# A change to a kernel

A Trainium2 kernel in Tile. Each change is traced through the code before it is run; then its result is given, and at the end why.

## The inputs

From the reference program:

~~~python
D_MODEL = 2048
BATCH = 1
SEQ = 256
DEPTH = 1
N_MIXERS = 3
N_HEADS = 16
HEAD_DIM = D_MODEL // N_HEADS
D_FF = 4 * D_MODEL
CONV_WIDTH = 31
MOBA_BLOCK = 256
MOBA_TOPK = 3
MOBA_Q_CHUNK = 16
FOX_Q_BLOCK = 128
NORM_EPS = 1e-6
NEG_INF = -1e30
LAYER_MIXERS = tuple(i % N_MIXERS for i in range(DEPTH))
N_CONV = LAYER_MIXERS.count(0)
N_MOBA = LAYER_MIXERS.count(1)
N_FOX = LAYER_MIXERS.count(2)
kernel_name = 'hybrid_conv_moba_fox_decoder'
_drawn_inputs = setup_inputs
def setup_inputs(seed: int = 0) -> dict:
    key = jax.random.key(seed)
    ks = iter(jax.random.split(key, 32))
    d = D_MODEL
    sd = d ** -0.5
    return {
        'x': _normal(next(ks), (BATCH, SEQ, d), 1.0),
        'c': _normal(next(ks), (BATCH, d), 1.0),
        'norm1_g': 1.0 + _normal(next(ks), (DEPTH, d), 0.02),
        'norm2_g': 1.0 + _normal(next(ks), (DEPTH, d), 0.02),
        'mod_w': _normal(next(ks), (DEPTH, d, 6 * d), 0.5 * sd),
        'mod_b': _normal(next(ks), (DEPTH, 6 * d), 0.02),
        'mlp_w1': _normal(next(ks), (DEPTH, d, D_FF), sd),
        'mlp_w2': _normal(next(ks), (DEPTH, D_FF, d), D_FF ** -0.5),
        'conv_w_in': _normal(next(ks), (N_CONV, d, 2 * d), sd),
        'conv_b_in': _normal(next(ks), (N_CONV, 2 * d), 0.02),
        'conv_dw_w': _normal(next(ks), (N_CONV, CONV_WIDTH, d), CONV_WIDTH ** -0.5),
        'conv_dw_b': _normal(next(ks), (N_CONV, d), 0.02),
        'conv_ln_g': 1.0 + _normal(next(ks), (N_CONV, d), 0.02),
        'conv_ln_b': _normal(next(ks), (N_CONV, d), 0.02),
        'conv_w_out': _normal(next(ks), (N_CONV, d, d), sd),
        'conv_b_out': _normal(next(ks), (N_CONV, d), 0.02),
        'moba_w_qkv': _normal(next(ks), (N_MOBA, d, 3 * d), sd),
        'moba_q_g': 1.0 + _normal(next(ks), (N_MOBA, HEAD_DIM), 0.02),
        'moba_k_g': 1.0 + _normal(next(ks), (N_MOBA, HEAD_DIM), 0.02),
        'moba_w_o': _normal(next(ks), (N_MOBA, d, d), sd),
        'fox_w_in': _normal(next(ks), (N_FOX, d, 4 * d + N_HEADS), sd),
        'fox_b_f': 2.0 + _normal(next(ks), (N_FOX, N_HEADS), 0.5),
        'fox_q_g': 1.0 + _normal(next(ks), (N_FOX, HEAD_DIM), 0.02),
        'fox_k_g': 1.0 + _normal(next(ks), (N_FOX, HEAD_DIM), 0.02),
        'fox_w_o': _normal(next(ks), (N_FOX, d, d), sd),
    }
def setup_inputs(seed=0):
    import zlib
    import numpy as np
    out = dict(_drawn_inputs(seed))
    spreads = {}
    factors = {'norm1_g': 4.607,
     'norm2_g': 3.335,
     'conv_b_in': 4.783,
     'conv_ln_g': 4.246,
     'conv_ln_b': 4.767,
     'conv_b_out': 2.942,
     'conv_dw_b': 7.004}
    for name, (base, spread) in spreads.items():
        noise = np.random.default_rng([zlib.crc32(name.encode()), seed]).standard_normal(out[name].shape)
        drawn = base * np.exp(spread * noise) if base else spread * noise
        out[name] = jnp.asarray(drawn.astype(out[name].dtype))
    for name, factor in factors.items():
        out[name] = (out[name] * factor).astype(out[name].dtype)
    return out
~~~

## The kernel

This version passes the check below. Parts that the changes do not touch are left out, as marked.

~~~python
from contextlib import ExitStack
from functools import partial
from itertools import chain
import concourse.bass as bass
import concourse.tile as tile
from concourse import mybir
from concourse._compat import with_exitstack
F32 = mybir.dt.float32
F32R = mybir.dt.float32r
AF = mybir.ActivationFunctionType
ALU = mybir.AluOpType
PSUM = bass.MemoryType.PSUM
P = 128
T = 256
D = 2048
KT = D // P
FF = 4 * D
QUARTERS = FF // D
# ... lines 19 to 46 left out
SHIFT = 2
# ... lines 48 to 58 left out
UNSCALED = 2
K_OUTER = [("out", 0), ("up", 0, 1)]
SIDE = 14
SPLIT_LOADS = [("col", SC1 * KT + KT - 1), ("col", SH1 * KT + KT - 1), ("first", KT - 1)]
POOLED = [("out", i) for i in range(6)] + [("up", 0, 1), ("up", 0, 2)]
IN_PSUM = range(1, 6)
LATE_GATE = {("up", 0): [0, 0, 0, 1, 1, 1, 1, 0], ("down", 0): [1, 0, 0, 0, 0, 1, 1, 0], ("down", 1): [0, 2, 0, 2, 2, 3, 0, 0]}
SEVEN = (1, 2, 3)
SUMS_AT = (2, 1, 3, 4)
# ... lines 68 to 76 stand in the diff
    nc = tc.nc
    const = ctx.enter_context(tc.tile_pool(name="const", bufs=1))
    wts = ctx.enter_context(tc.tile_pool(name="wts", bufs=1))
    acts = ctx.enter_context(tc.tile_pool(name="acts", bufs=1))
    scratch = ctx.enter_context(tc.tile_pool(name="scratch", bufs=1, space=bass.MemoryType.DRAM))
    tmp = ctx.enter_context(tc.tile_pool(name="tmp", bufs=2))
    ps = ctx.enter_context(tc.tile_pool(name="ps", bufs=2, space=PSUM))
    v = const.tile([P, NVEC], F32, name="v")
    cond = const.tile([P, KT, P], F32, name="cond")
# ... lines 86 to 90 left out
        at = VEC[name] + j
# ... lines 92 to 111 left out
    for i in range(2):
        p = ps.tile([P, 2, 2 * T], F32, name="mm", bufs=2)
# ... lines 114 to 117 left out
    cb = cond.rearrange("p k n -> p (k n)")
    nc.scalar.activation(cz[:, :, 3], col("c", 0, KT), AF.Silu)
    state = {"used": 0}
    modc = const.tile([P, 6 * KT], F32, name="modc")
    for w in (SC1, G1, SC2, G2):
        nc.vector.tensor_scalar(col("modb", w * KT, KT), col("modb", w * KT, KT), 1.0, None, op0=ALU.add)
# ... lines 124 to 131 left out
    HALF = KT // 2
# ... lines 133 to 139 left out
    def source(key):
        kind = key[0]
        if kind == "mod":
            return mod_r[ROWS.index(key[1]), key[2]]
        if kind == "tile":
            return mod_t[TILES.index(key[1])]
        if kind == "col":
            return mod_c[COLS.index(key[1])]
        if kind == "first":
            return w_first[key[1]]
        if kind == "in":
            return w_in[key[1] + key[2] * KT]
        if kind == "out":
            return w_out[2 * key[1] + key[2]]
        if kind == "up":
            return w1[key[1], key[2], key[3]]
        if kind == "down":
            return w2[key[1], key[2], key[3]]
        if kind == "seven":
            return w1[key[1], PLAIN[key[2]], key[3]]
        if kind == "x":
# ... lines 161 to 164 left out
    def top_up():
        while todo and waiting[home(todo[0])] < room[home(todo[0])]:
            key = todo.pop(0)
# ... lines 168 to 171 left out
            elif tag == "first":
                raw[key] = start_pool.tile([P, 2 * HELD, P], F32, name="first", bufs=FIRST)
            elif tag == "x":
# ... lines 175 to 179 left out
            with tc.issue_after(state["load"].ins) if "load" in state else ExitStack():
# ... lines 181 to 186 left out
    def take(key, hold=False):
# ... lines 188 to 191 left out
        return raw.pop(key)
# ... lines 193 to 195 left out
    def split_w(key, engine, w=None):
        w = take(key) if w is None else w
        if key[:2] == ("up", 0) and key[2] < UNSCALED:
            shown[key] = w
        halves = []
        for h in range(2):
            ks = slice(h * HALF, (h + 1) * HALF)
            hi = wts.tile([P, HALF, P], F32R, name="hi", bufs=6)
            lo = wts.tile([P, HALF, P], F32R, name="lo", bufs=6)
            with tc.issue_after(state["silu"]) if key == ("out", 1, 1) else ExitStack():
                with tc.issue_after(state["part"]) if key[0] == "in" and "part" in state else ExitStack():
                    state["w_hi"] = nc.scalar.activation(hi, w[:, ks, :], AF.Copy).ins
            by = nc.vector if key == ("in", HELD, 0) and h == 0 else engine
            with tc.issue_after(state["e_end"]) if key[0] == "out" and engine is nc.vector else ExitStack():
                with tc.issue_after(state["part_sum"]) if key[0] == "in" and "part_sum" in state else ExitStack():
                    end = by.tensor_tensor(lo, w[:, ks, :], hi.bitcast(F32), op=ALU.subtract)
            if by is nc.gpsimd:
                state["pool"] = end.ins
            else:
                state["w_lo_of"] = state.get("w_lo_of", [end.ins])[-1:] + [end.ins]
                state["w_lo"] = end.ins
            halves.append((hi, lo))
        parts[key] = halves
    def split_act(dst, src, on_act=True):
# ... lines 220 to 223 left out
        state["lo_end"] = nc.vector.tensor_tensor(dst[:, :, T : 2 * T], src, dst[:, :, 0:T].bitcast(F32), op=ALU.subtract).ins
    def mm(p, c, key, acts_of, ks=range(KT), merged=False):
        halves = parts[key]
        for k in ks:
            hi, lo = halves[k // HALF]
            m = acts_of[k // 2][:, k % 2, :]
            if merged:
                out_p, begin, end = p[:, c, 0:T], k == 0, k == KT - 1
                w = hi[:, k % HALF, :]
                nc.tensor.matmul(out_p, w, m[:, 0:T], start=begin, stop=False)
                nc.tensor.matmul(out_p, w, m[:, T : 2 * T], start=False, stop=False)
                state["mm_end"] = nc.tensor.matmul(out_p, lo[:, k % HALF, :], m[:, 0:T], start=False, stop=end)
                continue
            nc.tensor.matmul(p[:, c, :], hi[:, k % HALF, :], m, start=(k == 0), stop=(k == KT - 1))
            state["mm_end"] = nc.tensor.matmul(
                p[:, c, T : 2 * T], lo[:, k % HALF, :], m[:, 0:T], start=False, stop=(k == KT - 1),
                skip_group_check=True,
            )
    def mm_pair(p, job, k2):
        for third in (False, True):
            for j in range(2):
                k = 2 * k2 + j
                m = hl[k2][:, j, :]
                for c in range(2):
                    hi, lo = [w[:, k % HALF, :] for w in parts[job + (c,)][k // HALF]]
                    out_p = p[:, c, 0:T]
                    if third:
                        state["mm_end"] = nc.tensor.matmul(out_p, hi, m[:, T : 2 * T], start=False, stop=k == KT - 1)
                    else:
# ... lines 253 to 267 stand in the diff
            steps = [(k, r) for r in sums for k in range(HALF)]
        for k, (t, cs, p) in steps:
            hi, lo = [w[:, 4 * (k % 2) : 4 * (k % 2) + 4, :].rearrange("p k n -> p (k n)")[:, cs]
# ... lines 271 to 281 stand in the diff
            for task in tasks.pop(state["job"], []):
                task()
    def behind(c):
        return tc.issue_after(state.pop("turn_end")) if c and "turn_end" in state else ExitStack()
    def split_seven(q, m):
        name = {1: "x", 5: "x", 6: "x", 4: "x", 7: "w", 3: "z", 2: "y"}[m]
        if m == 1:
            for n in "xw":
                for c in range(2):
# ... lines 291 to 295 left out
        for c in range(2):
            if m in PLUS:
                with tc.issue_after(state["w_lo_of"][c]):
                    nc.vector.tensor_tensor(chain[name, c], chain[name, c], chain[PLUS[m], c], op=ALU.add)
            if m in (6, 4):
                release()
        for c in range(2):
# ... lines 303 to 306 left out
            if c == 0:
                run_tasks()
    def last_tile(name):
        return ("down", QUARTERS - 1) + TILE_OF[name]
    def split_eight(m):
        name = OPERAND[m]
        for n in {1: "xw", 7: "z", 2: "y"}.get(m, ""):
            chain[n] = take(last_tile(n), True)
        if m in PLUS:
            with tc.issue_after(state["w_lo"]):
# ... lines 317 to 336 stand in the diff
    def four_sums(x0, x1):
        a, b, c, d = [two() for _ in range(4)]
        for dst, src in ((a, x0), (b, x1)):
            nc.vector.tensor_tensor(dst, src[:, :, 0:T].bitcast(F32), src[:, :, T : 2 * T].bitcast(F32), op=ALU.add)
        one, two_ = slice(0, P), slice(P, 2 * P)
        for dst, y0, y1 in (
            (c[:, :, one], a[:, :, two_], b[:, :, two_]), (d[:, :, one], a[:, :, one], c[:, :, one]),
            (c[:, :, two_], a[:, :, two_], a[:, :, one]), (d[:, :, two_], b[:, :, one], d[:, :, one]),
        ):
# ... lines 346 to 376 stand in the diff
                      for w in parts["seven", q, m, k // 4][k // 2 % 2]]
            if m in (1, 2, 4):
                at = k + (HALF if m != 1 else 0)
                t = P if m == 4 else 0
                p_hi, p_lo = [hl[at // 2][:, at % 2, n : n + P] for n in (t, T + t)]
            else:
                s = sums_of[{5: 0, 6: 1, 7: 2, 3: 3}[m]][k // 4].rearrange("p a (b n) -> p (a b) n", b=2)[:, k % 4, :]
                p_hi, p_lo = s[:, 0:P], s[:, P : 2 * P]
            begin, end = k == 0 and m not in (2, 3), k == HALF - 1
            nc.tensor.matmul(p, p_hi, hi, start=begin, stop=False, skip_group_check=True)
            nc.tensor.matmul(p, p_hi, lo, start=False, stop=False, skip_group_check=True)
            nc.tensor.matmul(p, p_lo, hi, start=False, stop=end, skip_group_check=True)
    def make_sums(k2):
        a, b, c, d = four_sums(hl[k2], hl[k2 + 4])
        for ms, src, hi in (((0, 2), c, a), ((1, 3), d, b)):
            nc.scalar.activation(hi.bitcast(F32R), src, AF.Copy)
            nc.vector.tensor_tensor(src.bitcast(F32R), src, hi, op=ALU.subtract)
            for j, m in enumerate(ms):
                for h, part in enumerate((hi, src)):
                    nc.sync.dma_start(kept[m, :, 2 * k2 : 2 * k2 + 2, h, :], part[:, :, P * j : P * j + P])
    def load_sum(m):
        sums_of[m] = []
        for h in range(2):
            s = mp.tile([P, 2, 2 * T], F32R, name="u2", bufs=HALF)
            with tc.issue_after(state["load"].ins) if m in (1, 3) else ExitStack():
# ... lines 402 to 405 left out
    def turn(k2):
        b = two()
        nc.vector.transpose(b.rearrange("p a t -> p (a t)"), pair_of(xs, k2).rearrange("p a t -> p (a t)"))
        nc.sync.dma_start(turned[2 * k2 : 2 * k2 + 2].rearrange("k p t -> p k t"), b)
    def turn_out(flat, t, p):
        b = two().rearrange("p a t -> p (a t)")
# ... lines 412 to 417 left out
    def turn_block(q, n, sums):
        flat = new_flat()
        for t, _, p in sums:
            turn_out(flat, t, p)
        square(q, n, turn_in(flat))
    def turn_in(flat):
        halves = [two() for _ in range(2)]
        for h, s in enumerate(halves):
# ... lines 426 to 430 left out
        return halves
    def square(q, n, halves):
        for h, s in enumerate(halves):
# ... lines 434 to 436 left out
            else:
                nc.vector.scalar_tensor_tensor(s, s, 0.0, s, op0=ALU.max, op1=ALU.mult)
            k2 = 2 * n + h
            u2[k2] = mp.tile([P, 2, 2 * T], F32R, name="u2", bufs=HALF)
            split_act(u2[k2], s)
    def fetch(n):
        pieces = []
        for t in range(2):
            b = two().rearrange("p a t -> p (a t)")
# ... lines 446 to 455 left out
    def mod_chunk(nb, kg, w=None):
# ... lines 457 to 459 left out
        begin, end = b == 0 and kg == 0, nb == ends[group[0]] and kg == 3
        if begin:
            mod_finish()
            row_ps.append(ps.tile([P, 512], F32, name="row", bufs=1))
        for k in range(4):
            state["row_end"] = nc.tensor.matmul(
                row_ps[0][32 * k : 32 * k + 32, :], cz[:, 4 * kg + k, 3 - b : 35 - b], w[:, 4 * k : 4 * k + 4, :],
                start=begin, stop=end,
            )
        if end:
            r = tmp.tile([P, 512], F32, name="rowsb", bufs=1)
            with urgent(), tc.issue_after(state["hi_end"]):
                nc.scalar.activation(r, row_ps.pop(), AF.Copy)
# ... lines 473 to 481 left out
    def shift_row(at, w):
        if at == 0:
            row_ps.append(ps.tile([P, 512], F32, name="row", bufs=1))
# ... lines 485 to 490 left out
    def fold_shift():
        n = 2 * UNSCALED
        r = tmp.tile([P, 512], F32, name="rowsb", bufs=1)
        p = ps.tile([P, 512], F32, name="row", bufs=1)
        with urgent():
            nc.scalar.activation(r[:, 0 : n * P], row_ps.pop()[:, 0 : n * P], AF.Copy)
# ... lines 497 to 499 left out
    def mod_bias(at, n, src):
        cs = slice(at, at + n)
        which, k = divmod(at, KT)
        if which in amps:
            g = col("n1g" if which == SC1 else "n2g", k, n)
            nc.vector.tensor_tensor(src, src, col("modb", at, n), op=ALU.add)
            nc.vector.tensor_tensor(amps[which][:, k : k + n], src, g, op=ALU.mult)
        else:
            return nc.vector.tensor_tensor(modc[:, cs], src, col("modb", at, n), op=ALU.add)
    def mod_finish():
        while pending:
            ats, nj, r = pending.pop(0)
            n = len(ats)
            p = ps.tile([P, 512], F32, name="row", bufs=1)
            with urgent():
# ... lines 515 to 518 left out
                for b, at in enumerate(ats):
                    some = len(TILES) if at == TILES[0] else nj
                    with tc.issue_after(state["lo_end"]) if "lo_end" in state else ExitStack():
                        mod_bias(at, some, p[:, 0 : nj * n].rearrange("p (j n) -> p n j", n=n)[:, b, 0:some])
    def mod_col_halves(at):
# ... lines 524 to 526 left out
        for h in range(2):
            ks = slice(h * HALF, (h + 1) * HALF)
            in_order(lambda: nc.vector.scalar_tensor_tensor(
                w[:, ks, :], w[:, ks, :], 1.0, cond[:, ks, :], op0=ALU.mult, op1=ALU.mult, accum_out=accs[h]
            ))
        in_order(lambda: nc.vector.scalar_tensor_tensor(
            accs[0], accs[0], other, col("modb", at), op0=ALU.add, op1=ALU.add
        ))
        if which in amps:
            in_order(lambda: nc.vector.tensor_tensor(amps[which][:, k : k + 1], accs[0], col("n1g", k), op=ALU.mult))
    def mod_col(at, w=None):
# ... lines 538 to 540 left out
        if which == SC2:
            return nc.vector.scalar_tensor_tensor(w, w, 1.0, cb, op0=ALU.mult, op1=ALU.mult, accum_out=acc)
        if which == SH2 and "cond" in state:
            n = HALF * P
            for half, total in zip(state["cond"], (acc, rest2[:, k : k + 1])):
                nc.vector.scalar_tensor_tensor(w[:, 0:n], w[:, 0:n], 1.0, half, op0=ALU.mult, op1=ALU.mult, accum_out=total)
                w = w[:, n:]
            return None
        with tc.issue_after(state["e_end"]) if "e_end" in state else ExitStack():
            end = nc.vector.scalar_tensor_tensor(w, w, 1.0, cb, op0=ALU.mult, op1=ALU.mult, accum_out=acc)
        if which in amps:
            return nc.vector.scalar_tensor_tensor(
                amps[which][:, k : k + 1], acc, col("modb", at), col("n1g", k), op0=ALU.add, op1=ALU.mult
            )
        return end if which == SH2 else mod_bias(at, 1, acc)
# ... lines 556 to 559 left out
    def mods(keys):
        for key in keys:
            if key[0] == "mod":
                mod_chunk(*key[1:])
            elif key[0] == "tile":
# ... lines 565 to 569 left out
    def column_sum(p, tiles, first=True, last=True):
        for i, s in enumerate(tiles):
            end = nc.tensor.matmul(p, ones, s, start=first and i == 0, stop=last and i == len(tiles) - 1).ins
        return end
    def inverse_root(ms, src, scale, r, then=None):
        w = two()
# ... lines 576 to 581 left out
        nc.vector.scalar_tensor_tensor(ms, src, EPS / scale, q, op0=ALU.add, op1=ALU.mult)
        nc.vector.scalar_tensor_tensor(r, ms, 3.0 / scale, guess, op0=ALU.subtract, op1=ALU.mult)
# ... lines 584 to 586 left out
    def ps_two():
        return ps.tile([P, 2, T], F32, name="acc", bufs=2)
    def two():
        return tmp.tile([P, 2, T], F32, name="two", bufs=6)
# ... lines 591 to 596 left out
    hl = [None] * HALF
    def new_hl(k2):
        hl[k2] = acts.tile([P, 2, 2 * T], F32R, name="hl", bufs=HALF)
        return hl[k2]
    def scaled(k2, r):
        n = two()
        nc.vector.tensor_tensor(n, pair_of(xs, k2), spread(r), op=ALU.mult)
# ... lines 604 to 618 left out
    jobs = [("in", i) for i in range(KT)] + [("out", i) for i in range(HALF)]
    for q in range(QUARTERS):
        if q in SEVEN:
            jobs += [("up", q) + m if isinstance(m, tuple) else ("seven", q, m) for m in SEVEN_JOBS]
        else:
            jobs += [("up", q, i) for i in range(HALF)]
        if q < QUARTERS - 1:
            jobs += [("down", q, i) for i in (0, 2, 1, 3, 4, 5, 6, 7)]
        else:
            jobs += [("eight",) + m if isinstance(m, tuple) else ("down", q, m) for m in LAST_JOBS]
    def by_tokens(job):
        return job[0] == "down" or job[0] == "up" and job[1:] not in ((0, 0), (0, 1))
    quota = {("in", i): n for i, n in enumerate(LATE_IN)}
    quota.update({("out", i): LATE_OUT[i] for i in range(HALF)})
    after = {}
    for job in jobs:
        n = quota.get(job, 0)
        after[job], late = late[:n], late[n:]
# ... lines 637 to 652 left out
    for n, job in enumerate(jobs):
# ... lines 654 to 683 left out
    def evac(p, cs=slice(0, 2), out=None):
# ... lines 685 to 691 left out
    p = ps.tile([P, 512], F32, name="small", bufs=1)
    for k2 in range(HALF):
# ... lines 694 to 705 left out
        p = ps.tile([P, 512], F32, name="row", bufs=1)
# ... lines 707 to 712 left out
    for _ in range(2):
        p = ps.tile([P, 2, 2 * T], F32, name="mm", bufs=2)
        held += [pair(p[:, n, :]) for n in range(2)]
    held += [ps.tile([P, 2, T], F32, name="acc", bufs=2) for _ in range(2)]
    held += [pair(ps.tile([P, 512], F32, name=name, bufs=1)) for name in ("small", "row")]
# ... lines 718 to 729 left out
    def last_half(w, h, engine_end):
        hi, lo = [wts.tile([P, HALF, P], F32R, name=name, bufs=6) for name in ("hi", "lo")]
        with tc.issue_after(engine_end):
            end = nc.scalar.activation(hi, w[:, h * HALF : (h + 1) * HALF, :], AF.Copy).ins
# ... lines 734 to 737 left out
        for h, (hi, lo) in enumerate(halves):
# ... lines 739 to 757 left out
    for k in range(KT):
# ... lines 759 to 762 left out
        if c == 0:
            n = two()
            in_order(lambda: nc.vector.tensor_tensor(n, pair_of(xs, k // 2), spread(r1), op=ALU.mult))
            h2 = two()
# ... lines 767 to 775 left out
        with tc.issue_after(state["hi_end"]) if last else ExitStack():
# ... lines 777 to 779 left out
        state["hi_end"] = nc.scalar.activation(hl[k // 2][:, c, 0:T], h, AF.Copy).ins
# ... lines 781 to 786 left out
    last_mm(hl[HALF - 1][:, 1, :], ((hi_a, lo_a), (hi_b, lo_b)))
# ... lines 788 to 801 left out
    def tap(out, acc, ct, j):
        s, w = tap_of(ct, j)
        if j == 0:
            end = nc.vector.tensor_scalar(out, s, w, col("dwb", ct), op0=ALU.mult, op1=ALU.add)
        elif acc is None and ct < UNSHIFTED:
            end = nc.vector.tensor_scalar(out, s, w, None, op0=ALU.mult)
        elif acc is None:
            end = nc.vector.scalar_tensor_tensor(out, s, w, state["small"][:, T : 2 * T], op0=ALU.mult, op1=ALU.add)
        else:
            end = nc.vector.scalar_tensor_tensor(out, s, w, acc, op0=ALU.mult, op1=ALU.add)
        state["tap"] = end.ins
    def join(out, acc, s):
        nc.vector.tensor_tensor(out, acc, s, op=ALU.add)
    def one_sum(ct):
        acc = ps_two()[:, 0, :]
# ... lines 817 to 819 left out
    def two_sums(ct):
        accs = [ps_two()[:, 0, :] for _ in range(2)]
# ... lines 822 to 828 left out
    def shared_taps(n):
        at, total = POOL_TILE, cv(POOL_TILE)
        slots = [cvs[3][:, m, :] for m in range(4)] + [cv(11)]
        slots += [cp.tile([P, T], F32, name="part", bufs=2) for _ in range(n - len(slots))]
        with urgent(), tc.issue_after(state["sg"].ins), tc.issue_after(state["pool"]):
# ... lines 834 to 839 left out
            for part in slots[:n]:
                state["part_sum"] = nc.gpsimd.tensor_tensor(total, total, part, op=ALU.add).ins
    def stream():
        for pair in PAIRS:
            for _ in zip(*[one_sum(ct) for ct in pair]):
# ... lines 845 to 849 left out
    def advance(n):
        for _ in range(n):
            next(conv_taps, None)
    def find_shift():
        state["small"] = ps.tile([P, 512], F32, name="small", bufs=1)
        p = state["small"][:, 0:T]
        end = column_sum(p, [cv(k) for k in range(SHIFT)])
        state["shift"] = cp.tile([P, T], F32, name="shift", bufs=1)
        for dst in (state["small"][:, T : 2 * T], state["shift"]):
            nc.scalar.activation(dst, p, AF.Copy, scale=-1.0 / (SHIFT * P))
        return end
    def add_shift(tiles, n):
        by = state["small"][:, None, T : 2 * T].to_broadcast([P, n, T])
        return nc.vector.tensor_tensor(tiles, tiles, by, op=ALU.add).ins
    def sum_round(pairs, first=False, last=()):
        for n, tiles in enumerate(zip(*pairs)):
            for m, t in enumerate(tiles):
                g = 2 * n + m
                state["stats_end"] = nc.tensor.matmul(
                    state["small"][32 * g : 32 * g + 32, 0:T], ones[:, 0:32], t, start=first, stop=m in last,
# ... lines 870 to 874 left out
    def fold_stats(sums):
        st = ps.tile([P, 2, 2 * T], F32, name="mm", bufs=2)
        for n in range(2):
            nc.tensor.matmul(st[:, n, 0:T], col("fold", n * P, P), sums, start=True, stop=False)
        return st
    def add_stats(st, pairs, last):
        for n, (d, q) in enumerate(pairs):
# ... lines 882 to 885 left out
    def copy_wide(ct, both=True):
        wides[ct] = cp.tile([P, 4, T + 28], F32, name="wide", bufs=2)
        for q in range(4):
            for g in range(4):
                dst = wides[ct][32 * q : 32 * q + 32, g, :]
                src = u[ct][32 * g : 32 * g + 32, q : q + T + 28]
                if both and g % 2 and g + q > 1:
# ... lines 893 to 896 left out
    def make_diag(ct):
        diags[ct] = cp.tile([P, 32, 32], F32, name="diag", bufs=2)
        at = PE_TILES.index(ct)
        with tc.issue_after(state["pool"]):
            nc.gpsimd.tensor_tensor(
# ... lines 902 to 904 left out
                op=ALU.mult,
            )
    def pe_conv(ct, sq=None):
        wide = wides.pop(ct)
        diag = diags.pop(ct)
        p = ps.tile([P, 2, 2 * T], F32, name="mm", bufs=2)[:, 0, 0:T] if sq is None else ps_two()[:, 0, :]
# ... lines 911 to 916 left out
        with urgent():
            if ct >= 14:
                state["cv_end"] = nc.vector.scalar_tensor_tensor(
                    cv(ct), p, col("dwb", ct), state["shift"], op0=ALU.add, op1=ALU.add
# ... lines 921 to 925 left out
    def gate(i, t2):
        sg = two()[:, 0, :]
        state["sg"] = nc.scalar.activation(sg, t2[:, 1, :], AF.Sigmoid, bias=col("b_in", KT + i))
        u[i] = ubufs[i % len(ubufs)]
        state["gated"] = nc.vector.scalar_tensor_tensor(
            u[i][:, PAD : PAD + T], t2[:, 0, :], col("b_in", i), sg, op0=ALU.add, op1=ALU.mult
        ).ins
        return sg
    def mix(ct):
        with tc.issue_after(find_shift()) if ct == SHIFT_AT else ExitStack():
            pe_conv(ct)
    with urgent():
        split_w(jobs[HELD] + (0,), nc.gpsimd)
# ... lines 939 to 943 left out
        with tc.issue_after(state["sg"].ins):
            split_w(jobs[HELD] + (1,), nc.gpsimd)
# ... lines 946 to 949 left out
    def at_job(at, f, *args):
        tasks.setdefault(at, []).append(partial(f, *args))
    def read_block(at, q, n, flat):
        with tc.issue_after(state["load"].ins) if n > 1 else ExitStack():
            halves = turn_in(flat)
        at_job(at, square, q, n, halves)
    def block_out(at, q, n, sums):
        flat = new_flat()
        for t, _, p in sums:
# ... lines 959 to 961 left out
        else:
            at_job(at + 1, read_block, at + 2, q, n, flat)
    def after_seven(at, q, m):
        if m == 6:
            nc.vector.tensor_tensor(kept_of[1], bank[6], kept_of[1], op=ALU.subtract)
            nc.vector.tensor_tensor(kept_of[7], bank[7], kept_of[1], op=ALU.add)
            nc.vector.tensor_tensor(kept_of[1], bank[3], kept_of[1], op=ALU.add)
            flats = kept_of["flats"] = [new_flat() for _ in range(2)]
            turn_out(flats[1], 0, kept_of[1])
            nc.vector.tensor_tensor(kept_of[5], kept_of[5], kept_of[7], op=ALU.add)
            turn_out(flats[1], 1, kept_of[5])
            at_job(at + 1, read_block, at + 3, q, 0, flats[1])
        if m == 2:
            turn_out(kept_of["flats"][0], 0, bank[2])
        if m == 4:
            nc.vector.tensor_tensor(kept_of[7], bank[4], kept_of[7], op=ALU.subtract)
            turn_out(kept_of["flats"][0], 1, kept_of[7])
            read_block(at + 2, q, 2, kept_of["flats"][0])
    def scale_y(s, at, piece):
        nc.vector.tensor_tensor(s, s, cb[:, at], op=ALU.mult)
        nc.vector.tensor_tensor(s, s, piece, op=ALU.add)
    tasks = {}
    state["job"] = KT + HALF - 2
    chain, sums_of, kept_of, last_sums = {}, {}, {}, {}
    for n, job in enumerate(jobs):
# ... lines 987 to 990 left out
        if n < len(jobs) - 1:
            splits(jobs[n + 1])
        for d, ahead, ms in ((2, ("seven", 1), (0, 2)), (1, ("seven", 7), (3,)), (1, ("up", 2), (1,))):
            if n < len(jobs) - d and jobs[n + d][::2] == ahead and jobs[n + d][1] in SEVEN:
# ... lines 995 to 1002 left out
        kind, i = job[0], job[-1]
        if kind == "seven":
            if i == 1:
                bank = {m: ps.tile([P, 512], F32, name=name, bufs=1) for m, name in ((1, "small"), (5, "row"))}
                bank.update({m: ps_two().rearrange("p a t -> p (a t)") for m in (6, 7)})
                bank.update({2: bank[1], 3: bank[5], 4: bank[7]})
                kept_of.update({1: tmp.tile([P, 512], F32, name="rowsb", bufs=1),
                                5: mp.tile([P, 512], F32, name="q5", bufs=1), 7: pad[:, 0:512]})
            mm_seven(bank[i], job[1], i)
            with urgent():
                if i in (1, 5):
                    nc.scalar.activation(kept_of[i], bank[i], AF.Copy)
            if i in (6, 2, 4):
                at_job(n + 1, after_seven, n + 1, job[1], i)
# ... lines 1017 to 1042 stand in the diff
            mm(p, 0, job + (0,), xa, range(SIDE))
            for at in range(2 * UNSCALED):
                shift_row(at, shown.pop(("up", 0, at // 2, at % 2)))
            fold_shift()
            mm(p, 0, job + (0,), xa, range(SIDE, KT))
            mm(p, 1, job + (1,), xa)
        elif job == ("out", 0):
            for k2 in range(HALF):
                with tc.issue_after(state["row_end"].ins) if k2 == 1 else ExitStack():
                    mm_pair(p, job, k2)
# ... lines 1053 to 1055 left out
        elif job in K_OUTER:
            for k2 in range(HALF):
                for c in range(2):
                    mm(p, c, job + (c,), xa if plain else hl, range(2 * k2, 2 * k2 + 2))
        elif kind == "in":
            rows = [key for key in after[job] if key[0] != "col"] if i < KT - 1 else []
            for c in range(2) if i < KT - 1 else (1, 0):
                for ks in (range(HALF), range(HALF, KT)):
                    with tc.issue_after(state.pop("rows_end")) if "rows_end" in state else ExitStack():
                        mm(p, c, job + (c,), hl, ks, i == KT - 1)
            if not CONV_AT.get(n):
                with tc.issue_after(state["mm_end"].ins):
# ... lines 1068 to 1074 stand in the diff
        with tc.issue_after(state["mm_end"].ins) if kind == "in" else ExitStack():
            mod_finish()
        if n == KT - 3:
            for key in cols_in:
                w = take(key)
                with tc.issue_after(state["tap"]):
                    state["col"] = mod_col(key[1], w).ins
        if n == KT - 2:
            scale_col(scales[0])
# ... lines 1084 to 1086 left out
        if kind == "in":
            with urgent(), tc.issue_after(state["col"]) if n >= KT - 3 else ExitStack():
# ... lines 1089 to 1093 left out
            if n == KT - 4:
                nc.gpsimd.tensor_tensor(cv(POOL_TILE), cv(POOL_TILE), state["shift"], op=ALU.add)
# ... lines 1096 to 1100 left out
            if n == KT - 1:
                state["e_end"] = nc.vector.tensor_tensor(cv(12), cv(12), state["shift"], op=ALU.add).ins
# ... lines 1103 to 1127 left out
            sq15 = two()
# ... lines 1129 to 1134 left out
            sums = two()[:, 0, :]
            with urgent(), tc.issue_after(state["conv_end"].ins):
                sum_round([(cv(k), sq[:, k - 12, :]) for k in (12, 13)], last=(1,))
                sum_round([(cv(14), sq[:, 2, :])], last=(0,))
                nc.scalar.activation(sums, state["small"][:, 0:T], AF.Copy)
# ... lines 1140 to 1144 left out
            with urgent(), tc.issue_after(state["row_end"].ins):
                st = fold_stats(sums)
# ... lines 1147 to 1163 left out
            nc.vector.tensor_tensor(gb, modc[:, G1 * KT : G1 * KT + KT], col("b_out", 0, KT), op=ALU.mult)
            with urgent():
                mu = cvp.tile([P, T], F32, name="mu")
                mu2 = cvp.tile([P, T], F32, name="mu2")
                factor = ps.tile([P, 512], F32, name="small", bufs=1)
# ... lines 1169 to 1171 left out
                nc.vector.scalar_tensor_tensor(ms, st[:, 1, 0:T], 1.0 / D, mu2, op0=ALU.mult, op1=ALU.subtract)
                r = inverse_root(ms, ms, 1.0, factor[:, 0:T], AF.Silu)
            for k2 in range(HALF):
                e = two()
                if k2 == 0:
                    with urgent():
                        nc.gpsimd.tensor_tensor(e, pair_of(cvs, 0), spread(mu), op=ALU.subtract)
                        new_hl(0)
                        f = [ps_two()[:, 0, :] for _ in range(2)]
                        for c in range(2):
                            nc.vector.tensor_tensor(e[:, c, :], e[:, c, :], r, op=ALU.mult)
                        for c in range(2):
                            with tc.issue_after(state["hi_end"]) if c else ExitStack():
                                nc.scalar.activation(f[c], e[:, c, :], AF.Silu, bias=col("lnb", c), scale=col("lng", c))
                            state["hi_end"] = nc.scalar.activation(hl[0][:, c, 0:T], f[c], AF.Copy).ins
                            nc.vector.tensor_tensor(
                                hl[0][:, c, T : 2 * T], f[c], hl[0][:, c, 0:T].bitcast(F32), op=ALU.subtract
                            )
                    continue
                f = ps_two()
                with urgent():
                    nc.gpsimd.tensor_tensor(e, pair_of(cvs, k2), spread(mu), op=ALU.subtract)
                    state["e_end"] = nc.vector.tensor_tensor(e, e, spread(r), op=ALU.mult).ins
# ... lines 1195 to 1207 left out
            mp = ctx.enter_context(tc.tile_pool(name="mlp", bufs=1, side="right"))
            u2 = [None] * HALF
            sums = {}
# ... lines 1211 to 1213 left out
        if kind == "out":
# ... lines 1215 to 1218 left out
            with urgent():
                for c in range(2):
                    k = 2 * i + c
                    with tc.issue_after(state["next_hi"]) if i == HALF - 2 else ExitStack():
                        nc.scalar.activation(t2[:, c, :], t2[:, c, :], AF.Identity, scale=mcol(G1, k), bias=gb[:, k : k + 1])
                nc.vector.tensor_tensor(xp, t2, xp, op=ALU.add)
            ss = two()
            nc.scalar.activation(ss, xp, AF.Square)
            if i == 0:
                nc.gpsimd.tensor_tensor(sqacc, ss[:, 0, :], ss[:, 1, :], op=ALU.add)
            elif i < HALF - 1:
                for c in range(2):
                    nc.gpsimd.tensor_tensor(sqacc, sqacc, ss[:, c, :], op=ALU.add)
            a = two()
# ... lines 1233 to 1237 left out
            xa[i] = mp.tile([P, 2, 2 * T], F32R, name="u2", bufs=HALF)
            split_act(xa[i], a)
            if i == IN_PSUM[0]:
                state["cond"] = []
                for h in range(2):
                    half = ps.tile([P, 2, 2 * T], F32, name="mm", bufs=2).rearrange("p a b -> p (a b)")
                    with tc.issue_after(state["silu"]):
                        nc.scalar.activation(half, cb[:, h * HALF * P : (h + 1) * HALF * P], AF.Copy)
# ... lines 1246 to 1251 left out
            if i == HALF - 1:
                mod_finish()
                cs = slice(SH2 * KT, SH2 * KT + KT)
                nc.vector.tensor_tensor(rest2, rest2, col("modb", SH2 * KT, KT), op=ALU.add)
                nc.vector.tensor_tensor(modc[:, cs], modc[:, cs], rest2, op=ALU.add)
                nc.scalar.activation(shz[:, :, 0], modc[:, SH2 * KT : SH2 * KT + KT], AF.Copy)
                sp = ps.tile([P, 512], F32, name="small", bufs=1)
# ... lines 1259 to 1261 left out
        elif kind == "up":
            if job[1:] == (0, 0):
                for k2 in range(HALF):
                    modulate(k2, scaled(k2, r2), SH2, SC2, ps_two())
            if plain:
                with urgent():
                    t2 = evac(p)
                    a = two()
                    nc.vector.tensor_tensor(t2, t2, spread(r2), op=ALU.mult)
                    for c in range(2):
                        at = 2 * i + c
                        nc.scalar.activation(t2[:, c, :], t2[:, c, :], AF.Relu, bias=shc[:, at : at + 1])
                    nc.vector.tensor_tensor(a, t2, t2, op=ALU.mult)
                u2[i] = mp.tile([P, 2, 2 * T], F32R, name="u2", bufs=HALF)
# ... lines 1276 to 1281 stand in the diff
            mods(after[job])
            if job[1] == 0:
                if i == 0:
                    turned = scratch.tile([KT, P, T], F32, name="turned")
                    y = xs.rearrange("p k t -> p (k t)").rearrange("p (b f) -> p b f", b=2)
                turn(i)
# ... lines 1288 to 1296 stand in the diff
                with tc.issue_after(state["w_lo"]):
                    make_sums(SUMS_AT.index(i))
            if job == ("down", 1, 5):
                gates = scratch.tile([1, D], F32, name="gates")
                with tc.issue_after(state["load"].ins):
                    nc.sync.dma_start(gates[0].rearrange("(k p) -> p k", p=P), modc[:, G2 * KT : G2 * KT + KT])
            if job == ("down", 1, 7):
                with tc.issue_after(state["load"].ins):
                    nc.sync.dma_start(cb, gates.to_broadcast([P, D]))
# ... lines 1306 to 1309 left out
                continue
            for t, cs, p in sums.pop((kind, i // 2)):
                at = slice(512 * (i // 2) + cs.start, 512 * (i // 2) + cs.stop)
                s = y[:, t, at]
                if job[1] == 0:
                    nc.scalar.activation(s, p, AF.Copy)
                elif job[1] < QUARTERS - 1:
                    state["drain"] = nc.vector.tensor_tensor(s, p, s, op=ALU.add).ins
                    if job[1] == 2 and i < HALF - 1:
# ... lines 1319 to 1330 stand in the diff
    import concourse.bacc as bacc
    from concourse.bass_utils import run_bass_kernel_spmd
    def cols(a):
        return np.asarray(a).reshape(-1, P).T
    def blocks(w):
        kk, n = w.shape
        return np.ascontiguousarray(w.reshape(kk // D, KT, P, n // P, P).transpose(3, 0, 2, 1, 4))
    dww = np.asarray(conv_dw_w)[0].reshape(TAPS, KT, P).transpose(2, 1, 0).reshape(P, KT * TAPS)
    taps = np.zeros((32, D), np.float32)
# ... lines 1340 to 1352 left out
    w2 = np.asarray(mlp_w2)[0].reshape(QUARTERS, 2, 2, 4, P, 4, 512).transpose(0, 5, 1, 2, 4, 3, 6)
    w2 = np.ascontiguousarray(w2.reshape(QUARTERS, KT // 2, 2, P, KT, P))
    w1_tiles = blocks(np.asarray(mlp_w1)[0])[0 : KT // 4, 0]
    w1 = np.asarray(mlp_w1)[0].reshape(2, 2, 4, P, QUARTERS, 4, 512).transpose(4, 5, 0, 1, 3, 2, 6)
    w1 = np.ascontiguousarray(w1.reshape(QUARTERS, KT // 2, 2, P, KT, P))
# ... lines 1358 to 1375 left out
    aps = [nc.dram_tensor(n, a.shape, F32, kind="ExternalInput").ap() for n, a in arrays.items()]
    out = nc.dram_tensor("out", (P, 2, D), F32, kind="ExternalOutput").ap()
# ... lines 1378 to 1382 left out
~~~

## The check

Each version is built for the chip and then run in the instruction-level simulator with its race detector on. The run must end, and the outputs must be finite and agree with the reference within bounds. A version can fail by a data race, a semaphore race, a deadlock, NaN or inf, wrong values, a read of memory that it has not written, or a refusal by the build. The simulator fills memory that was never written with NaN and refuses most reads of bytes that still belong to an earlier tile. Tile gives a tile its slot at its first write; tiles of one tag take their slots in the order in which the code first writes them, while other ready work may be reordered; a deadlock over slots is found when the kernel is built.

## Change 1, to the kernel above

~~~diff
--- before.py
+++ after.py
@@ -68,9 +68,9 @@
 SEVEN_JOBS = (1, 5, 7, (2,), 3, (3,), 6, (6,), 2, 4, (7,))
 PLAIN = {"x": 4, "w": 0, "z": 1, "y": 5}
 PLUS = {5: "w", 7: "z", 6: "z", 4: "y"}
-LAST_JOBS = (0, 2, (1,), 4, (5,), (7,), 5, (3,), (6,), 6, (2,), (4,), 7)
-ENDS_HALF = [("down", QUARTERS - 1, i) for i in (0, 2)]
-TILE_OF = {"x": (3, 0), "w": (1, 0), "z": (1, 1), "y": (3, 1)}
+LAST_JOBS = (4, (1,), 6, (5,), (7,), (3,), 5, (6,), (2,), 1, (4,), 3, 7)
+TILE_OF = {"x": (2, 0), "w": (0, 0), "z": (0, 1), "y": (2, 1)}
+MORE = {(0, 0): (1, ALU.add), (0, 1): (5, ALU.add), (1, 1): (7, ALU.subtract)}
 OPERAND = {1: "x", 5: "x", 6: "x", 4: "x", 7: "w", 3: "z", 2: "y"}
 @with_exitstack
 def conv_block(ctx: ExitStack, tc: tile.TileContext, x, vec, dwq, c_row, mod_r, mod_t, mod_c, w_first, w_in, w_out, w1, w2, out):
@@ -253,15 +253,14 @@
                         nc.tensor.matmul(out_p, hi, m[:, 0:T], start=k == 0, stop=False)
                         nc.tensor.matmul(out_p, lo, m[:, 0:T], start=False, stop=False)
     def regions(job):
-        if job[:2] != ("down", QUARTERS - 1) or job[2] < 4:
+        if job[:2] != ("down", QUARTERS - 1):
             p = ps.tile([P, 2, 2 * T], F32, name="mm", bufs=2)
             return [(t, slice(0, 512), p[:, t, :]) for t in range(2)]
+        if job[2] < 4:
+            return [(t, slice(0, 512), bank[m]) for t, m in enumerate(((3, 6), (2, 4))[job[2] // 2])]
         if job[2] == 4:
-            return [(t, slice(0, 512), ps_two().rearrange("p a t -> p (a t)")) for t in range(2)]
-        halves = [ps_two()[:, 0, :], ps.tile([P, 512], F32, name="small", bufs=1)[:, 0:T]]
-        return [(0, slice(0, 512), ps_two().rearrange("p a t -> p (a t)"))] + [
-            (1, slice(n * T, n * T + T), p) for n, p in enumerate(halves)
-        ]
+            state["both"] = [ps.tile([P, 2, 2 * T], F32, name="mm", bufs=2) for _ in range(2)]
+        return [(t, slice(0, 512), p[:, job[2] // 2 - 2, :]) for t, p in enumerate(state["both"])]
     def mm_tokens(sums, job, acts_of, last):
         steps = [(k, r) for k in range(HALF) for r in sums]
         if last:
@@ -271,11 +270,12 @@
                       for w in parts[job + (k // 4,)][k // 2 % 2]]
             at = HALF * (job[2] % 2) + k
             m = acts_of[at // 2][:, at % 2, :]
-            begin, end = at == 0, at == (HALF if job in ENDS_HALF else KT) - 1
+            begin, end = at == 0 or job == ("down", QUARTERS - 1, 1) and t == 1 and at == HALF, at == KT - 1
+            shared = job[:2] == ("down", QUARTERS - 1)
             p_hi, p_lo = [m[:, n : n + P] for n in (t * P, T + t * P)]
-            nc.tensor.matmul(p, p_hi, hi, start=begin, stop=False)
-            nc.tensor.matmul(p, p_hi, lo, start=False, stop=False)
-            nc.tensor.matmul(p, p_lo, hi, start=False, stop=end)
+            nc.tensor.matmul(p, p_hi, hi, start=begin, stop=False, skip_group_check=shared)
+            nc.tensor.matmul(p, p_hi, lo, start=False, stop=False, skip_group_check=shared)
+            nc.tensor.matmul(p, p_lo, hi, start=False, stop=end, skip_group_check=shared)
     def run_tasks():
         state["job"] += 1
         with tc.issue_after(state["w_lo"]), tc.issue_after(state["w_hi"]):
@@ -317,20 +317,23 @@
                 nc.vector.tensor_tensor(chain[name], chain[name], chain[PLUS[m]], op=ALU.add)
         if m in (6, 4):
             release()
+        if m == 1:
+            run_tasks()
         split_w(("eight", m), nc.vector, chain[name])
         if m in (7, 4):
             release()
-        run_tasks()
+        if m != 1:
+            run_tasks()
     def mm_eight(p, m):
         for k in range(4):
             hi, lo = [w[:, 4 * (k % 2) : 4 * (k % 2) + 4, :].rearrange("p k n -> p (k n)") for w in parts["eight", m][k // 2]]
             if m in (1, 2, 4):
-                at, t = HALF + k + (0 if m == 1 else 4), P if m == 4 else 0
+                at, t = k + (0 if m == 1 else 4), P if m == 4 else 0
                 p_hi, p_lo = [u2[at // 2][:, at % 2, n : n + P] for n in (t, T + t)]
             else:
                 t = P if m in (7, 3) else 0
                 p_hi, p_lo = [last_sums[k // 2, m in (6, 3)][:, k % 2, n : n + P] for n in (t, T + t)]
-            begin, end = k == 0 and m not in (2, 3, 4), k == 3
+            begin, end = k == 0 and m not in (2, 3), k == 3
             nc.tensor.matmul(p, p_hi, hi, start=begin, stop=False, skip_group_check=True)
             nc.tensor.matmul(p, p_hi, lo, start=False, stop=False, skip_group_check=True)
             nc.tensor.matmul(p, p_lo, hi, start=False, stop=end, skip_group_check=True)
@@ -346,31 +349,26 @@
             nc.vector.tensor_tensor(dst, y0, y1, op=ALU.subtract)
         return a, b, c, d
     def make_last_sums(k2):
-        _, _, c, d = four_sums(u2[4 + k2], u2[6 + k2])
+        _, _, c, d = four_sums(u2[k2], u2[2 + k2])
         for j, src in enumerate((c, d)):
             last_sums[k2, bool(j)] = acts.tile([P, 2, 2 * T], F32R, name="hl", bufs=HALF)
             split_act(last_sums[k2, bool(j)], src)
-    def finish(t, n, p, more, op=ALU.add):
-        at = slice(512 * n, 512 * n + 512)
-        g = two().rearrange("p a t -> p (a t)")
-        nc.vector.tensor_tensor(g, p, more, op=op)
-        nc.vector.tensor_tensor(g, g, cb[:, at], op=ALU.mult)
-        state["y_end"] = nc.vector.tensor_tensor(y[:, t, at], y[:, t, at], g, op=ALU.add)
-        nc.sync.dma_start(out[:, t, at], y[:, t, at])
-    def after_eight(m):
-        if m == 6:
-            v = two().rearrange("p a t -> p (a t)")
-            w = kept_of[7]
-            nc.vector.tensor_tensor(v, bank[6], kept_of[1], op=ALU.subtract)
-            nc.vector.tensor_tensor(w, bank[7], v, op=ALU.add)
-            nc.vector.tensor_tensor(v, v, kept_of[5], op=ALU.add)
-            finish(0, 0, whole[0][0], v)
-            nc.vector.tensor_tensor(kept_of[5], kept_of[5], w, op=ALU.add)
-            finish(1, 0, whole[0][1], kept_of[5])
-        if m == 2:
-            finish(0, 1, whole[1][0], kept_of[1])
-        if m == 4:
-            finish(1, 1, whole[1][1], kept_of[7], ALU.subtract)
+    def after_eight():
+        v, w = kept_of[1], kept_of[7]
+        nc.vector.tensor_tensor(v, bank[6], v, op=ALU.subtract)
+        nc.vector.tensor_tensor(w, bank[7], v, op=ALU.add)
+        nc.vector.tensor_tensor(kept_of[5], kept_of[5], w, op=ALU.add)
+    def finish(n, t, cs, p):
+        at = slice(512 * n + cs.start, 512 * n + cs.stop)
+        s = y[:, t, at]
+        g = two().rearrange("p a t -> p (a t)")[:, cs]
+        with tc.issue_after(state["y_end"].ins) if "y_end" in state else ExitStack():
+            if (n, t) in MORE:
+                m, op = MORE[n, t]
+                nc.vector.tensor_tensor(g, p, kept_of[m], op=op)
+            nc.vector.tensor_tensor(g, g if (n, t) in MORE else p, cb[:, at], op=ALU.mult)
+        state["y_end"] = nc.vector.tensor_tensor(s, s, g, op=ALU.add)
+        nc.sync.dma_start(out[:, t, at], s)
     def mm_seven(p, q, m):
         for k in range(HALF):
             hi, lo = [w[:, 4 * (k % 2) : 4 * (k % 2) + 4, :].rearrange("p k n -> p (k n)")
@@ -1017,26 +1015,23 @@
             continue
         if kind == "eight":
             if i == 1:
-                whole = {b: [p for _, _, p in sums.pop(("down", b))] for b in range(2)}
                 kept_of.update({1: tmp.tile([P, 512], F32, name="rowsb", bufs=1),
                                 5: mp.tile([P, 512], F32, name="q5", bufs=1), 7: pad[:, 0:512]})
-                bank = {3: whole[0][0], 2: whole[1][0], 4: whole[1][1]}
-            if i in (1, 5, 7, 6):
-                bank[i] = ps.tile([P, 512], F32, name="small" if i in (1, 7) else "row", bufs=1)
+                bank = {m: ps.tile([P, 512], F32, name=name, bufs=1) for m, name in ((1, "small"), (5, "row"))}
+                bank.update({m: ps_two().rearrange("p a t -> p (a t)") for m in (7, 6)})
+                bank.update({2: bank[1], 3: bank[5], 4: bank[7]})
             mm_eight(bank[i], i)
             with urgent():
                 if i in (1, 5):
                     nc.scalar.activation(kept_of[i], bank[i], AF.Copy)
-            if i == 4:
-                after_eight(4)
-            elif i in (6, 2):
-                at_job(n + 1, after_eight, i)
+            if i == 6:
+                at_job(n + 1, after_eight)
             continue
         if kind == "out" and i > 0:
             p = ps_two()
         elif not by_tokens(job):
             p = ps.tile([P, 2, 2 * T], F32, name="mm", bufs=2)
-        if by_tokens(job) and i % 2 == 0:
+        if by_tokens(job) and (i % 2 == 0 or ("down", QUARTERS - 1, i - 1) not in jobs and job[1] == QUARTERS - 1):
             sums[kind, i // 2] = regions(job)
         plain = kind == "up" and job[1] == 0 and i < UNSCALED
         if job == ("up", 0, 0):
@@ -1068,7 +1063,7 @@
                     mods(rows)
                 state["rows_end"] = state["row_end"].ins
         elif by_tokens(job):
-            mm_tokens(sums[kind, i // 2], job, u2 if kind == "down" else hl, job[:2] == ("down", QUARTERS - 1) and i >= HALF - 2)
+            mm_tokens(sums[kind, i // 2], job, u2 if kind == "down" else hl, n == len(jobs) - 1)
         else:
             for c in range(2):
                 mm(p, c, job + (c,), hl, merged=kind == "out")
@@ -1276,6 +1271,8 @@
                 split_act(u2[i], a)
             elif i % 2 and job[1] in SEVEN:
                 at_job(n + 1, block_out, n + 1, job[1], i // 2, sums.pop((kind, i // 2)))
+                for k2 in range(2) if job == ("up", QUARTERS - 1, 7) else ():
+                    at_job(n + 1, make_last_sums, k2)
             elif i % 2:
                 with urgent():
                     turn_block(job[1], i // 2, sums.pop((kind, i // 2)))
@@ -1288,9 +1285,6 @@
         else:
             with tc.issue_after(state["w_lo"]), tc.issue_after(state.get("drain", state["w_lo"])):
                 mods(after[job])
-            if job == ("down", QUARTERS - 1, 2):
-                for k2 in range(2):
-                    at_job(n + 1, make_last_sums, k2)
             if job[1] == 0 and i in SUMS_AT:
                 if i == SUMS_AT[0]:
                     kept = scratch.tile([4, P, HALF, 2, P], F32, name="kept")
@@ -1319,12 +1313,10 @@
                         scale_y(s, at, pieces[i // 2][t])
                     elif job[1] == 2:
                         at_job(n + 4, scale_y, s, at, pieces[i // 2][t])
+                elif i in (1, 5):
+                    at_job(n + 1, finish, i // 2, t, cs, p)
                 else:
-                    g = two().rearrange("p a t -> p (a t)")[:, cs]
-                    with tc.issue_after(state["y_end"].ins) if "y_end" in state else ExitStack():
-                        nc.vector.tensor_tensor(g, p, cb[:, at], op=ALU.mult)
-                    state["y_end"] = nc.vector.tensor_tensor(s, s, g, op=ALU.add)
-                    nc.sync.dma_start(out[:, t, at], s)
+                    finish(i // 2, t, cs, p)
 def kernel(x, c, norm1_g, norm2_g, mod_w, mod_b, mlp_w1, mlp_w2, conv_w_in, conv_b_in, conv_dw_w,
            conv_dw_b, conv_ln_g, conv_ln_b, conv_w_out, conv_b_out, **unused):
     import numpy as np
~~~

### Trace

1. Hunks in order.
   - Constants: `LAST_JOBS` becomes `(4, (1,), 6, (5,), (7,), (3,), 5, (6,), (2,), 1, (4,), 3, 7)`. `TILE_OF` moves to tiles of jobs 0 and 2. `ENDS_HALF` goes and `MORE` arrives.
   - `regions`: last-quarter jobs below 4 use `bank` entries. Job 4 allocates two `mm` tiles in `state["both"]`, and job 6 shares them.
   - `mm_tokens`: `begin` gains a case for job 1, `end` loses one, and `skip_group_check=shared` is added.
   - `split_eight` / `mm_eight`: `run_tasks` is earlier for m=1, `at`, which picks the `u2` tile, drops by `HALF`, and m=4 now begins.
   - `make_last_sums` uses u2[0..3]. `finish` and `after_eight` are rewritten.
   - Main loop, "eight": banks come from `small`, `row` and two `acc` tiles.
   - Main loop, `sums[...] = regions(job)`: the condition is widened.
   - `mm_tokens` call: `last` holds only for the last job.
   - `make_last_sums` is queued after ("up", 3, 7). The last-quarter evacuation goes through `finish`.

2. Constants: `QUARTERS = FF // D` = 8192/2048 = 4, so the last quarter is q=3. The integer entries of `LAST_JOBS` are 4, 6, 5, 1, 3, 7. So ("down",3,0) and ("down",3,2) are not in `jobs`, while ("down",3,4) and ("down",3,6) are. The seven products replace the first K half of column blocks 0 and 1, which agrees with `TILE_OF` and with `at = k + (0 if m == 1 else 4)`.

3. PSUM count. `mm` is two tiles of 2 x 512 fp32, four banks; `acc` is two tiles of 512 fp32, two banks; `small` and `row` are one each: 8 in all, as before. `state["both"]` takes both `mm` slots; block 2 uses bank 0 of each tile and block 3 bank 1. Jobs 4 and 6 start them and 5 and 7 continue them, because `begin` is `at == 0` and `at = HALF * (job[2] % 2) + k`. No bank is shared by two groups there.

4. Is bank 7 overwritten by m=4 before it is read? `after_eight` is queued by m=6 at n+1, which is job (2,). `run_tasks` in that iteration comes from the split of ("down",3,1), so the reads of `bank[6]` and `bank[7]` are emitted before ("eight",4), whose `begin` is true at k=0. Tile orders the write after the recorded reads. This closes on program order.

5. Bank 6 as the region of job 1, t=1: `begin` is `at == 0 or job == (... 1) and t == 1 and at == HALF`, so at at=8 the bank is started afresh after `after_eight` has read it. Region t=0 is `bank[3]`, the `row` bank, which m=5 began and m=3 continued. Job 3 adds to `bank[2]` and `bank[4]`, after m=2 and m=4. The added terms in `MORE` are v for (0,0), kept 5 for (0,1) and minus kept 7 for (1,1), the same three as the removed `after_eight` used, with (1,0) now needing none because `bank[2]` already holds m1. The algebra matches.

6. Operands of `make_last_sums`: u2[0..3] belong to blocks 0 and 1 (`k2 = 2 * n + h`). Block 0 comes from `after_seven` at m=6 and block 1 from ("up",3,2) and ("up",3,3), both queued ahead of the task after ("up",3,7). The `hl` tiles it replaces were last read by the matmuls of ("up",3,7). The place is sound, provided the blocks themselves are.

7. The widened condition: `if by_tokens(job) and (i % 2 == 0 or ("down", QUARTERS - 1, i - 1) not in jobs and job[1] == QUARTERS - 1)`. By precedence this is even, or (absent and quarter 3). Intended trips: ("down",3,1), i-1=0 absent, true; ("down",3,3), 2 absent, true; ("down",3,5), 4 present, false; ("down",3,7), 6 present, false.
   - Does it also catch another kind? `by_tokens` is true for `job[0] == "up"` outside (0,0) and (0,1). `SEVEN = (1, 2, 3)` gives q=3 the jobs ("up",3,2), ("up",3,3), ("up",3,6), ("up",3,7).
   - ("up",3,2): even, `sums["up", 1]` = regions on an `mm` tile A.
   - ("up",3,3): odd, i-1=2, ("down",3,2) not in `jobs`, and `job[1]` is 3. The condition is true, although the kind is "up".
   - ("up",3,7): i-1=6, present, false.

8. Consequence at ("up",3,3). `regions` sees `job[:2] != ("down", 3)` and returns a new tile B of tag `mm`; `sums["up", 1]` now names B and A's sums are dropped. In `mm_tokens`, `at = 8 * 1 + k` runs from 8 to 15. `begin` needs `at == 0`, or the job ("down",3,1); both are false. So every matmul on B has `start=False`: none opens a group in either bank of B.

9. What B holds. Its slot was used by earlier `mm` tiles, such as those of quarter 2's down jobs, whose matmuls set the written bits of all 512 columns over 128 partitions. As the Trainium skill's PSUM text states, a matmul without `first_mm` adds onto the data where the bit is set, and nothing clears the bits between. So the first matmul into B accumulates, that is, it reads bytes left by the earlier tile, which B never wrote. The simulator refuses most reads of bytes that still belong to an earlier tile. Should it let this through, `block_out` would turn out a block missing its first K half and carrying stale sums, which are wrong values.

10. Can a later line close it? `at_job(n + 1, block_out, n + 1, job[1], i // 2, sums.pop((kind, i // 2)))` pops B, not A. A second place that adds A to B does not appear in the printed lines. `skip_group_check=shared` is false here, since `shared` needs ("down",3), so no exemption from the group check applies either.

11. Slots: A is released after its last matmul and B takes the other slot, so no slot cycle arises from this. The engines of the new instructions are legal: vector reads one PSUM operand in `finish`, with `kept_of` and `cb` in SBUF. The removed group split in `regions` takes no needed wait with it.

12. Weighing: the down-side rearrangement traces soundly, but the condition catches ("up",3,3) on every schedule, before any changed down job. Forecast: an accumulating matmul into a freshly allocated PSUM tile reads another tile's leftover data. Plain wrong values are the second possibility.

Verdict before the run: it reads memory that it has not written, or goes out of bounds (chance of passing: 4 in 100).

### Result

The version read memory that it had not written, or went out of bounds.

~~~text
RuntimeError: Attempt to read data for psum tensor mm_8227 (id: 107) accessed memory that's potentially conflicting with
  - mm_7819 (line 257, id: 101)
~~~

## Trying a fix

Steps 7 to 9 found this: `mm_8227` is likely their tile B, and `mm_7819`, to which line 257 belongs, an earlier user of its slot. The repair has to keep the new clause to the "down" kind; forcing a start would still lose A's half.

~~~diff
--- before.py
+++ after.py
@@ -1032,5 +1032,5 @@
         elif not by_tokens(job):
             p = ps.tile([P, 2, 2 * T], F32, name="mm", bufs=2)
-        if by_tokens(job) and (i % 2 == 0 or ("down", QUARTERS - 1, i - 1) not in jobs and job[1] == QUARTERS - 1):
+        if by_tokens(job) and (i % 2 == 0 or job[:2] == ("down", QUARTERS - 1) and ("down", QUARTERS - 1, i - 1) not in jobs):
             sums[kind, i // 2] = regions(job)
         plain = kind == "up" and job[1] == 0 and i < UNSCALED
~~~

("up", 3, 3) now keeps the pair of regions that ("up", 3, 2) opened, while ("down", 3, 1) and ("down", 3, 3) still get their banks. No tile is added. The traced sums and bank starts hold for the down jobs. The remaining risk is a second fault in the reordered last quarter: a slot cycle over the weight tiles or `two`, or a left-out line that assumes the old job order. Chance of passing: 77 in 100.

The patched version passed the check.

The pass bears out the forecast, and the order, slots and left-out lines it feared raised no error in the simulator; the patched version was not run on a chip. The patch cures the fault: ("up", 3, 3) keeps its pair of regions. It adds no order and gives up nothing of the change, and no other place to mend shows in the printed lines. The down-side hunks passed together, none tested alone.

## Why change 1 failed

The rule that decides the case is the one the Trainium skill gives on its PSUM page: a matmul without `first_mm` adds wherever the written bit is set, so a fresh accumulator needs a matmul with `first_mm` in its bank and quadrants before others add to it, or zeros written to it first. Here only the job at `at == 0` starts the group of an "up" block, so that job has to be the one that allocates it. Before the change `i % 2 == 0` alone ensured this for "up" jobs. On a chip, not run, block 1 would hold stale sums and lack its first K half.

The trace in hindsight. The cause was reached: steps 7 and 8 decided it, by running the condition over ("up",3,2), ("up",3,3) and ("up",3,7).

The recounts hold: integer entries 4, 6, 5, 1, 3, 7; `at` from 8 to 15; eight PSUM banks. Two details are false, though neither bears on the fault. In step 5 the added terms are not the same three: the removed `after_eight` added `kept_of[5]` to v before `finish(0, 0, whole[0][0], v)`, and the new one does not, because `bank[3]` already holds m5; the total still matches. In step 6, ("up",3,7) reads only `hl[4..7]`, since its `at` runs from 8 to 15; `hl[0..3]` were last read by ("up",3,6), which is earlier still.

Step 4 rests partly on the left-out body of `splits`, since the call of `run_tasks` for a "down" job is not printed. The result settles the doubt in step 9 whether the checker lets the stale accumulation through: it refuses the read. The failing run does not test the down-side steps; the patched version, which keeps those lines, passed.

To carry over. When an allocation condition that several job kinds share is widened, list every job of each kind that meets it, and for each fresh PSUM accumulator find the matmul that starts a group in its bank and quadrants, or the write of zeros that stands in for it.
